# A change to a kernel

A Trainium2 kernel in raw Bass. Each change is traced through the code before it is run; then its result is given, and at the end why.

## The inputs

From the reference program:

~~~python
D_MODEL = 1024
BATCH = 1
SEQ = 256
DEPTH = 2
CHUNK = 64
HEAD_DIM = 64
ATT_HEADS = 8
ATT_KV_HEADS = 2
ATT_GROUP = ATT_HEADS // ATT_KV_HEADS
WINDOW = 128
WIN_CHUNKS = WINDOW // CHUNK
RET_HEADS = 4
RET_QK_DIM = 64
RET_V_DIM = 128
D_ATT = ATT_HEADS * HEAD_DIM
D_KV = ATT_KV_HEADS * HEAD_DIM
D_RQK = RET_HEADS * RET_QK_DIM
D_RET = RET_HEADS * RET_V_DIM
D_MIX = D_ATT + D_RET
D_IN = D_ATT + 2 * D_KV + 2 * D_RQK + 2 * D_RET
SPLIT_POINTS = [D_ATT, D_ATT + D_KV, D_ATT + 2 * D_KV, D_ATT + 2 * D_KV + D_RQK,
                D_ATT + 2 * D_KV + 2 * D_RQK, D_ATT + 2 * D_KV + 2 * D_RQK + D_RET]
N_BUCKETS = 32
MAX_DISTANCE = 128
D_FF = 2816
N_EXPERTS = 8
TOP_K = 2
N_DENSE = (DEPTH + 1) // 2
N_MOE = DEPTH // 2
EPS = 1e-6
NEG = -1e30
kernel_name = "hybrid_swa_sink_retention_moe_block"
f32 = jnp.float32
_drawn_inputs = setup_inputs
def setup_inputs(seed: int = 0) -> dict:
    key = jax.random.key(seed)
    ks = jax.random.split(key, 16)
    nrm = lambda k, shape, scale: jax.random.normal(k, shape, f32) * scale
    return {
        "x": nrm(ks[0], (BATCH, SEQ, D_MODEL), 1.0),
        "ln_mix": 1.0 + nrm(ks[1], (DEPTH, D_MODEL), 0.02),
        "w_in": nrm(ks[2], (DEPTH, D_MODEL, D_IN), D_MODEL ** -0.5),
        "w_out": nrm(ks[3], (DEPTH, D_MIX, D_MODEL), D_MIX ** -0.5),
        "rel_bias_table": nrm(ks[4], (N_BUCKETS, ATT_HEADS), 0.5),
        "sinks": nrm(ks[5], (DEPTH, ATT_HEADS), 1.0),
        "ln_ffn": 1.0 + nrm(ks[6], (DEPTH, D_MODEL), 0.02),
        "ffn_w_gate": nrm(ks[7], (N_DENSE, D_MODEL, D_FF), D_MODEL ** -0.5),
        "ffn_w_up": nrm(ks[8], (N_DENSE, D_MODEL, D_FF), D_MODEL ** -0.5),
        "ffn_w_down": nrm(ks[9], (N_DENSE, D_FF, D_MODEL), D_FF ** -0.5),
        "router_w": nrm(ks[10], (N_MOE, D_MODEL, N_EXPERTS), D_MODEL ** -0.5),
        "exp_w_gate": nrm(ks[11], (N_MOE, N_EXPERTS, D_MODEL, D_FF), D_MODEL ** -0.5),
        "exp_w_up": nrm(ks[12], (N_MOE, N_EXPERTS, D_MODEL, D_FF), D_MODEL ** -0.5),
        "exp_w_down": nrm(ks[13], (N_MOE, N_EXPERTS, D_FF, D_MODEL), D_FF ** -0.5),
        "ln_final": 1.0 + nrm(ks[14], (D_MODEL,), 0.02),
    }
def setup_inputs(seed=0):
    import zlib
    import numpy as np
    out = dict(_drawn_inputs(seed))
    spreads = {}
    factors = {'sinks': 3.158, 'ln_final': 2.878}
    for name, (base, spread) in spreads.items():
        noise = np.random.default_rng([zlib.crc32(name.encode()), seed]).standard_normal(out[name].shape)
        drawn = base * np.exp(spread * noise) if base else spread * noise
        out[name] = __import__('jax').numpy.asarray(drawn.astype(out[name].dtype))
    for name, factor in factors.items():
        out[name] = (out[name] * factor).astype(out[name].dtype)
    return out
~~~

## The kernel

This version passes the check below. Parts that the changes do not touch are left out, as marked.

~~~python
from contextlib import ExitStack
import numpy as np
import concourse.bass as bass
from concourse import mybir
F32 = mybir.dt.float32
F32R = mybir.dt.float32r
I32 = mybir.dt.int32
U32 = mybir.dt.uint32
ALU = mybir.AluOpType
ACT = mybir.ActivationFunctionType
AX = mybir.AxisListType.X
P = 128
SEQ, D_MODEL, DEPTH = 256, 1024, 2
TT = SEQ // P
DK = D_MODEL // P
CHUNK, HEAD_DIM = 64, 64
NCH = SEQ // CHUNK
ATT_HEADS, KV_HEADS = 8, 2
PAIRS = ATT_HEADS // 2
RET_HEADS, RET_V = 4, 128
D_ATT = ATT_HEADS * HEAD_DIM
# ... lines 22 to 24 left out
N_BUCKETS, MAX_DISTANCE = 32, 128
D_FF = 2816
# ... lines 27 to 30 left out
REL = 192
# ... lines 32 to 34 left out
RING = 11
HIGHS, LOWS = 6, 3
IN_N = 256
IN_UNITS = D_IN // IN_N
OUT_UNITS = DK // 2
FC = 256
NJ = D_FF // FC
FT = D_FF // P
GU_UNITS = 2 * NJ
# ... lines 44 to 46 left out
GU_PIECES = 2 * GU_UNITS
MIX_UNITS = IN_UNITS + OUT_UNITS
MIX_PIECES = 2 * MIX_UNITS
# ... lines 50 to 53 left out
NC = len(E_CHUNKS)
GATE_WHOLE = {7: (0, 1), 23: (2, 3), 35: (4,), 43: (5,)}
UP_WHOLE = {15: (0, 1), 31: (2, 3), 39: (4,), 43: (5,)}
TURNED = {17: 0, 18: 1, 33: 2, 34: 3, 41: 4, 45: 5}
# ... lines 58 to 64 stand in the diff
SPREAD_BANKS = (4, 5, 6, 7)
C_ID, C_IOTA, C_TRI, C_ONE, C_DEC = 0, 128, 256, 384, 512
C_COS = C_DEC + RET_HEADS * 256
C_SIN = C_COS + TT * 64
# ... lines 69 to 72 left out
ROWS = 2 * SEQ
# ... lines 74 to 76 left out
def constants():
    c = np.zeros((P, C_ALL), np.float32)
# ... lines 79 to 98 left out
def bucket_rows():
    rel = np.arange(REL) - 127
    half = N_BUCKETS // 2
# ... lines 102 to 117 left out
def trunk(nc, x, ln_mix, w_in, w_out, rel_bias_table, sinks, ln_ffn, ffn_w_gate, ffn_w_up, ffn_w_down,
          router_w, exp_w_gate, exp_w_up, exp_w_down, ln_final, consts, buckets, zeros, out):
    with ExitStack() as ctx:
# ... lines 121 to 158 left out
        x_sb = sb("x_sb", [P, TT, D_MODEL])
        aT_hi = sb("aT_hi", [P, DK, SEQ], F32R)
        aT_lo = sb("aT_lo", [P, DK, SEQ], F32R)
# ... lines 162 to 167 left out
        xg = at("xg", 18432, [P, TT, D_MODEL])
# ... lines 169 to 181 left out
        gain_rows = at("gain_rows", 34816, [4 * DK, P])
        table_sb = at("table_sb", 28672, [N_BUCKETS, ATT_HEADS])
        table_rows = at("table_rows", 28928, [N_BUCKETS, ATT_HEADS, 64])
        bucket_sb = at("bucket_sb", 30976, [N_BUCKETS, REL])
        bias_rows = at("bias_rows", 31744, [P, PAIRS, REL])
# ... lines 187 to 205 left out
        psum = ctx.enter_context(nc.psum_tensor("psum", [P, 8, 512], F32))
        def bank(b):
            return psum[:, b, :]
# ... lines 209 to 222 left out
        def expert_products(q):
            if q < 32:
                k, first = q % 8, 2 * (q // 8 % 2)
# ... lines 226 to 228 left out
        gain_last = cst[:, C_DEC:C_DEC + D_MODEL]
        ident = cst[:, C_ID:C_ID + P]
# ... lines 231 to 233 left out
        scratch = nc.dram_tensor("scratch", [2 * ROWS, D_MODEL], F32, kind="Internal").ap()
        skew = nc.dram_tensor("skew", [ATT_HEADS, 64, REL], F32, kind="Internal").ap()
        first_landed = sem("first_landed")
        raw_landed = [sem(f"raw_landed{s}") for s in range(RING)]
        hi_made = sem("hi_made")
        lo_vec = sem("lo_vec")
        piece_used = sem("piece_used")
        x_landed = [sem(f"x_landed{h}") for h in range(2)]
        i_landed, c_landed, t_landed = sem("i_landed"), sem("c_landed"), sem("t_landed")
        g_landed, gain_turned, gain_ready = sem("g_landed"), sem("gain_turned"), sem("gain_ready")
# ... lines 244 to 246 left out
        rows_ready, rows_done, rows_out = sem("rows_ready"), sem("rows_done"), sem("rows_out")
        xg_made, xg_hi_made, xg_lo_made = sem("xg_made"), sem("xg_hi_made"), sem("xg_lo_made")
# ... lines 249 to 263 left out
        x_added = sem("x_added")
# ... lines 265 to 271 left out
        picked, gathered, g_hi, g_lo = sem("picked"), sem("gathered"), sem("g_hi"), sem("g_lo")
# ... lines 273 to 275 left out
        scratch_cleared, back_landed, back_added = sem("scratch_cleared"), sem("back_landed"), sem("back_added")
        oe_hi_made, oe_lo_made, spread = sem("oe_hi_made"), sem("oe_lo_made"), sem("spread")
        rstd_gathered, rstd_e_made = sem("rstd_gathered"), sem("rstd_e_made")
        out_made0, out_made1, out_written = sem("out_made0"), sem("out_made1"), sem("out_written")
# ... lines 280 to 282 left out
        for layer in range(DEPTH):
# ... lines 284 to 291 left out
        for u, (kind, _, _) in enumerate(front):
# ... lines 293 to 305 left out
        def raw_piece(slot, half):
            return raw[:, slot, half * PIECE:(half + 1) * PIECE]
        def high_part(act, p):
            if p >= FRONT_PIECES:
                return
            if p == 0:
                act.wait_ge(first_landed, 16)
            elif p % 2 == 0 or p == 1:
                act.wait_ge(raw_landed[(p // 2) % RING], front_landed[p // 2])
            if p >= HIGHS:
                act.wait_ge(piece_used, p - HIGHS + 1)
            nc.scalar.activation(high_slot(p), raw_piece((p // 2) % RING, p % 2), ACT.Copy).then_inc(hi_made, 1)
        def low_part(eng, p):
# ... lines 319 to 321 left out
            if p >= LOWS:
                eng.wait_ge(piece_used, p - LOWS + 1)
            eng.tensor_tensor(low_slot(p), raw_piece((p // 2) % RING, p % 2),
                              high_slot(p).bitcast(F32), ALU.subtract).then_inc(lo_vec, 1)
        def high_part_e(act, i, q):
# ... lines 327 to 329 left out
            if q % 2 == 0:
                act.wait_ge(raw_landed[slot], e_total[slot] * i + (front_total[slot] + e_landed[q // 2]))
            act.wait_ge(piece_used, FFN_PIECES * i + (FRONT_PIECES + q - HIGHS + 1))
            nc.scalar.activation(w_hi[:, q % HIGHS, :], raw_piece(slot, q % 2), ACT.Copy).then_inc(hi_made, 1)
        def low_part_e(eng, i, q):
# ... lines 335 to 337 left out
            eng.wait_ge(piece_used, FFN_PIECES * i + (FRONT_PIECES + q - LOWS + 1))
            eng.tensor_tensor(w_lo[:, q % LOWS, :], raw_piece(e_slot[q // 2], q % 2),
                              w_hi[:, q % HIGHS, :].bitcast(F32), ALU.subtract).then_inc(lo_vec, 1)
        block = ctx.enter_context(nc.Block())
        @block.sync
        def _(sp):
            def load(kind, slot, u, gate, up, down):
                if kind == "gu":
                    j, half = u // 2, u % 2
                    dst = raw[:, slot, :].rearrange("p (k g n) -> p k g n", k=4, g=2)
                    for g, w in enumerate((gate, up)):
                        src = w[half * 4 * P:(half + 1) * 4 * P, j * FC:(j + 1) * FC]
                        sp.dma_start(dst[:, :, g, :], src.rearrange("(k p) n -> p k n", p=P)).then_inc(raw_landed[slot], 16)
                else:
                    dst = raw[:, slot, :].rearrange("p (k n) -> p k n", k=2)
                    src = down[u * 2 * P:(u + 1) * 2 * P, :]
                    sp.dma_start(dst, src.rearrange("(k p) n -> p k n", p=P)).then_inc(raw_landed[slot], 16)
# ... lines 355 to 368 stand in the diff
                if u == 4:
                    sp.wait_ge(rows_out, 2)
                    sp.dma_start(skew.rearrange("(p h) q r -> (h q) p r", h=2), bias_rows[:]).then_inc(skew_written, 16)
                if u == 5:
                    sp.wait_ge(skew_written, 16)
                    flat = skew.rearrange("(p h) q r -> h p (q r)", h=2)
                    for h in range(2):
                        src = flat[h, :, 63:63 + 64 * (REL - 1)].rearrange("p (q r) -> q p r", r=REL - 1)[:, :, 0:128]
                        sp.dma_start(bias[64 * h:64 * h + 64, :, :], src).then_inc(bias_landed, 16)
                    sp.dma_start(cst[:, P:C_ALL], consts[:, P:C_ALL]).then_inc(c_landed, 16)
# ... lines 379 to 386 stand in the diff
                elif kind == "out":
                    load("down", slot, v, None, None, w_out[layer])
                else:
                    load(kind, slot, v, ffn_w_gate[0], ffn_w_up[0], ffn_w_down[0])
            def load_expert(i, e):
                for m in range(FFN_UNITS):
                    slot = e_slot[m]
                    q = 2 * (m - RING) + 1
                    sp.wait_ge(lo_vec, FFN_PIECES * i + (FRONT_PIECES + q + 1))
                    if m < 20:
# ... lines 397 to 399 left out
                        dst = raw[:, slot, :].rearrange("p (k n) -> p k n", k=ks)
                        src = w[0, bass.ds(e, 1), row:row + ks * P, col:col + width]
                        sp.dma_start(dst, src.rearrange("e (k p) n -> p (e k) n", p=P)).then_inc(raw_landed[slot], 16)
                    elif m < GU_UNITS:
                        dst = raw[:, slot, :].rearrange("p (k g n) -> p k g n", k=4, g=2)
                        for g, w in enumerate((exp_w_gate, exp_w_up)):
                            src = w[0, bass.ds(e, 1), (m % 2) * 4 * P:(m % 2 + 1) * 4 * P, 2560:D_FF]
                            sp.dma_start(dst[:, :, g, :], src.rearrange("e (k p) n -> p (e k) n", p=P)).then_inc(raw_landed[slot], 16)
                    else:
                        u = m - GU_UNITS
                        dst = raw[:, slot, :].rearrange("p (k n) -> p k n", k=2)
                        src = exp_w_down[0, bass.ds(e, 1), u * 2 * P:(u + 1) * 2 * P, :]
                        sp.dma_start(dst, src.rearrange("e (k p) n -> p (e k) n", p=P)).then_inc(raw_landed[slot], 16)
            with sp.Fori(0, N_EXPERTS) as i:
                load_expert(i, i)
            sp.wait_ge(route_ready, 1)
            n = sp.value_load(passes_i[0:1, 0:1], min_val=1, max_val=2)
            with sp.If(n > 1):
                with sp.Fori(N_EXPERTS, 2 * N_EXPERTS) as i:
# ... lines 419 to 426 stand in the diff
                sp.dma_start(out[0, P:2 * P, cols], y[:, 1, cols]).then_inc(out_written, 16)
            sp.wait_ge(out_written, 48)
        @block.gpsimd
        def _(pool):
            pool.dma_start(sink_all[:], sinks.rearrange("l h -> (l h)").partition_broadcast(P)).then_inc(sinks_landed, 16)
            def rope(layer, part):
# ... lines 433 to 438 left out
                for t in range(TT):
                    src = proj[:, t, u * IN_N:(u + 1) * IN_N].rearrange("p (h d) -> p h d", d=64)
                    dst = proj[:, t, part * IN_N:(part + 1) * IN_N].rearrange("p (h d) -> p h d", d=64)
                    tmp = rope_tmp[:, t * IN_N:(t + 1) * IN_N].rearrange("p (h d) -> p h d", d=64)
                    cos = cst[:, C_COS + 64 * t:C_COS + 64 * (t + 1)].unsqueeze(1).to_broadcast([P, 4, 64])
                    sin = cst[:, C_SIN + 64 * t:C_SIN + 64 * (t + 1)].unsqueeze(1).to_broadcast([P, 4, 64])
                    pool.tensor_tensor(dst, src, cos, ALU.mult).then_inc(pool_links, 1)
                    pool.tensor_tensor(tmp[:, :, 0::2], src[:, :, 1::2], sin[:, :, 0::2], ALU.mult).then_inc(pool_links, 1)
                    pool.tensor_tensor(tmp[:, :, 1::2], src[:, :, 0::2], sin[:, :, 1::2], ALU.mult).then_inc(pool_links, 1)
                    done = TT * (2 * layer + part) + t + 1
                    pool.wait_ge(pool_links, 3 * done)
                    pool.tensor_tensor(dst, dst, tmp, ALU.add).then_inc(roped, 1)
                    pool.wait_ge(roped, done)
# ... lines 452 to 460 stand in the diff
                        pool.wait_ge(skew_written, 16)
                        pool.wait_ge(piece_used, first + 1)
                        pool.memset(score[:, 0, :, 0:64], NEG).then_inc(pad_ready, 1)
                    if s == 7:
                        rope(layer, 0)
                    if s == 9:
                        rope(layer, 1)
# ... lines 468 to 473 stand in the diff
            pool.wait_ge(route_ready, 1)
            n = pool.value_load(passes_i[0:1, 0:1], min_val=1, max_val=2)
            pool.wait_ge(scratch_cleared, 32)
            rows = scratch.rearrange("(m p) d -> m p d", p=P)
            def scatter_pass(r):
                for e in range(LAST):
# ... lines 480 to 482 left out
                    pool.indirect_dma_start(scratch, bass.IndirectOffsetOnAxis(ap=row_e[:, v % 2, j:j + 1], axis=0), oe[:], None,
                                            bounds_check=2 * ROWS - 1, oob_is_err=False).then_inc(scattered, 16)
# ... lines 485 to 488 left out
                    pool.dma_start(back[:], rows[4 * r + m, :, :]).then_inc(back_landed, 16)
            scatter_pass(0)
            with pool.If(n > 1):
                scatter_pass(1)
# ... lines 493 to 505 stand in the diff
                if n == 0:
                    for h in range(2):
                        act.wait_ge(x_landed[h], 16)
                elif n < 4:
                    act.wait_ge(x_added, 4 * n)
                for t in range(TT):
                    nc.scalar.activation(squares[:, t, :], x_sb[:, t, :], ACT.Square,
# ... lines 513 to 516 left out
            def turned_high(n, tiles=range(DK)):
                for k in tiles:
                    if k % 2 == 0:
                        act.wait_ge(h_turned, 4 * n + k // 2 + 1)
                    nc.scalar.activation(aT_hi[:, k, :], turned(n, k), ACT.Copy, scale=gain_of(n, k)).then_inc(h_hi, 1)
            act.wait_ge(gain_turned, 1)
            nc.scalar.activation(gain_col[:], psum[:, 7, 2 * REL:2 * REL + 4 * DK], ACT.Copy).then_inc(gain_ready, 1)
            act.wait_ge(gain_ready, 1)
# ... lines 525 to 537 stand in the diff
                norm_squares(n)
                if layer == 0:
                    high(2)
                norm_root(n)
# ... lines 542 to 548 stand in the diff
                for s in range(MIX_PIECES):
                    if s < IN_PIECES and s % 2 == 1:
                        u = s // 2
                        act.wait_ge(rstd_made, n + 1)
                        act.wait_ge(piece_used, first + 2 * u + 2)
                        if u == COL_K // IN_N:
# ... lines 555 to 558 left out
                        nc.scalar.activation(proj[:, 0, u * IN_N:(u + 1) * IN_N], psum[:, proj_bank(layer, u, 0), 0:IN_N],
                                             ACT.Copy, scale=rstd[:, 2, 0:1]).then_inc(proj_act, 1)
                    if s == 6:
                        act.wait_ge(qk_turned, layer + 1)
                        nc.scalar.activation(q_att[:, :, 0:P], bank(0).rearrange("p (k t) -> p k t", k=4), ACT.Copy).then_inc(qk_ready, 1)
                        nc.scalar.activation(k_att[:], bank(2).rearrange("p (k t) -> p k t", k=2), ACT.Copy).then_inc(qk_ready, 1)
# ... lines 565 to 574 left out
                    if s == PROB_TURN:
                        for c in (0, 1):
                            act.wait_ge(prob_turned, NCH * layer + c + 1)
                            nc.scalar.activation(probT[:, c, :], bank(c), ACT.Copy).then_inc(probT_act, 1)
                    if s == RET_TURN:
                        act.wait_ge(r_turned, 2 * layer + 1)
                        nc.scalar.activation(qk_ret[:, :, 0:P], bank(2).rearrange("p (k t) -> p k t", k=4), ACT.Copy).then_inc(r_ready, 1)
                    if s == 17:
                        act.wait_ge(piece_used, first + IN_PIECES)
# ... lines 584 to 589 left out
                    if s == RET_OUT:
                        for t in range(TT):
                            act.wait_ge(r_out, TT * layer + t + 1)
                            nc.scalar.activation(o_sq[:, t, :], bank(2 + t), ACT.Square).then_inc(r_squared, 1)
# ... lines 594 to 619 left out
                for s in range(FFN_PIECES):
                    j = s // 4
                    if s < GU_PIECES and s % 4 == 3:
                        act.wait_ge(rstd_made, n + 1)
                        for t in range(TT):
                            act.wait_ge(piece_used, first + 4 * j + 4)
# ... lines 626 to 639 left out
            for t in range(TT):
                act.wait_ge(xg_made, t + 1)
                nc.scalar.activation(xg_hi[:, t, :], xg[:, t, :], ACT.Copy).then_inc(xg_hi_made, 1)
# ... lines 643 to 648 left out
            def gather_high(v, b):
                act.wait_ge(gathered, 4 * v + (b + 1))
                nc.scalar.activation(aT_hi[:, 2 * b:2 * b + 2, :], bank(b).rearrange("p (k t) -> p k t", k=2), ACT.Copy).then_inc(g_hi, 1)
            act.wait_ge(route_ready, 1)
            n_pass = act.value_load(passes_i[0:1, 0:1], min_val=1, max_val=2)
            def output_scaled(r, e):
                v, j = e // 2, e % 2
                act.wait_ge(piece_used, FFN_PIECES * (N_EXPERTS * r + e) + (FRONT_PIECES + FFN_PIECES))
# ... lines 657 to 661 left out
            def output_high(r):
                for b in range(2):
                    if b == 0:
                        act.wait_ge(down_half, r + 1)
                    else:
                        act.wait_ge(piece_used, FFN_PIECES * N_EXPERTS * r + (FRONT_PIECES + FFN_PIECES * N_EXPERTS))
                    nc.scalar.activation(oe_hi[:, 512 * b:512 * (b + 1)], bank(6 + b), ACT.Copy).then_inc(oe_hi_made, 1)
            def act_expert(r, e):
# ... lines 670 to 679 left out
                for q in range(FFN_PIECES):
                    for c in GATE_WHOLE.get(q, ()):
                        act.wait_ge(piece_used, FFN_PIECES * i + (FRONT_PIECES + q + 1))
# ... lines 683 to 698 left out
                    high_part_e(act, i, q + HIGHS)
# ... lines 700 to 711 left out
            for half in range(2):
                for t in range(TT):
                    cols = slice(512 * half, 512 * (half + 1))
                    act.wait_ge(x_added, n_pass * 4 + (9 + 2 * half + t))
                    nc.scalar.activation(squares[:, t, cols], x_sb[:, t, cols], ACT.Square,
# ... lines 717 to 725 stand in the diff
            low = lambda p: low_part(dve, p)
            def factor(var, root, scratch, fac):
                link(dve.reciprocal(fac, root))
                link(dve.tensor_tensor(scratch, fac, fac, ALU.mult))
                link(dve.tensor_tensor(scratch, scratch, var, ALU.mult))
                link(dve.tensor_scalar(scratch, scratch, -0.5, 1.5, ALU.mult, ALU.add))
                return dve.tensor_tensor(fac, fac, scratch, ALU.mult)
            def norm_var(n):
                dve.wait_ge(squared, TT * (n + 1))
                dve.tensor_scalar(rstd[:, 0, :], ssum[:], 1.0 / D_MODEL, EPS, ALU.mult, ALU.add).then_inc(var_made, 1)
# ... lines 736 to 739 left out
            def turned_low(n, tiles=range(DK)):
                for k in tiles:
                    dve.wait_ge(h_hi, DK * n + (k | 1) + 1)
                    dve.scalar_tensor_tensor(out=aT_lo[:, k, :], in0=turned(n, k), scalar=gain_of(n, k), in1=aT_hi[:, k, :].bitcast(F32),
                                             op0=ALU.mult, op1=ALU.subtract).then_inc(h_lo, 1)
            def add_to_x(n, banks, last):
                for half in range(2):
                    for t in range(TT):
                        if 2 * half + t < 3:
                            dve.wait_ge(product_out, 3 * n + 2 * half + t + 1)
                        else:
                            dve.wait_ge(piece_used, last + 1)
# ... lines 752 to 757 stand in the diff
                n = 2 * layer
                turned_low(n, range(4))
                low(0 if layer == 0 else first - 1 + LOWS)
# ... lines 761 to 768 stand in the diff
                norm_factor(n)
                if layer == 0:
                    dve.wait_ge(sinks_landed, 16)
                    for h in range(2):
                        rows = slice(64 * h, 64 * h + 64)
                        src = sink_all[rows, :].rearrange("p (l k h) -> p l k h", l=DEPTH, h=2)[:, :, :, h]
                        link(dve.tensor_copy(sinkc[rows, :, :], src))
                    link(dve.tensor_scalar(nsinkc[:], sinkc[:], -1.0, None, ALU.mult))
                for s in range(MIX_PIECES):
                    if s < IN_PIECES and s % 2 == 1:
                        u = s // 2
                        dve.wait_ge(rstd_made, n + 1)
                        dve.wait_ge(piece_used, first + 2 * u + 2)
                        if u == COL_K // IN_N:
                            keys = psum[:, proj_bank(layer, u, 1), 0:128].rearrange("p (h d) -> p h d", h=KV_HEADS)
                            for twice in range(2):
                                dve.tensor_scalar(k_twice[:, 1, :, twice, :], keys, rstd[:, 2, 1:2], None, ALU.mult).then_inc(k_doubled, 1)
                        dve.tensor_scalar(proj[:, 1, u * IN_N:(u + 1) * IN_N], psum[:, proj_bank(layer, u, 1), 0:IN_N],
                                          rstd[:, 2, 1:2], None, ALU.mult).then_inc(proj_vec, 1)
                    if s == 6:
                        dve.wait_ge(qk_turned, layer + 1)
                        dve.tensor_copy(q_att[:, :, P:2 * P], bank(1).rearrange("p (k t) -> p k t", k=4)).then_inc(qk_ready, 1)
# ... lines 791 to 794 left out
                    if s == 7:
                        dve.wait_ge(bias_landed, 32)
                        dve.wait_ge(pad_ready, layer + 1)
                        for c in range(NCH):
                            lo = 64 if c == 0 else 0
                            dve.wait_ge(scored, NCH * layer + c + 1)
                            link(dve.scalar_tensor_tensor(
                                out=score[:, c, :, lo:128], in0=bank(c).rearrange("p (k s) -> p k s", k=PAIRS)[:, :, lo:128],
                                scalar=HEAD_DIM ** -0.5, in1=bias[:, :, lo:128], op0=ALU.mult, op1=ALU.add))
                            cols = slice(c * PAIRS, (c + 1) * PAIRS)
                            link(dve.tensor_reduce(smax[:, cols], score[:, c, :, :], AX, ALU.max))
                            dve.scalar_tensor_tensor(out=nmax[:, cols], in0=smax[:, cols], scalar=-1.0, in1=nsinkc[:, layer, :],
                                                     op0=ALU.mult, op1=ALU.min).then_inc(max_ready, 1)
# ... lines 808 to 811 left out
                    if s == 9:
# ... lines 813 to 815 left out
                        for c0, dst0, src0 in ((1, 0, 0), (1, 64, 64), (0, 0, 64), (0, 64, 0)):
                            for c in (c0, c0 + 2):
                                r = rden[:, c * PAIRS:(c + 1) * PAIRS].unsqueeze(2).to_broadcast([P, PAIRS, 64])
                                dve.tensor_tensor(prob[:, c, :, dst0:dst0 + 64], score[:, c, :, src0:src0 + 64], r,
                                                  ALU.mult).then_inc(prob_ready, 1)
                    if s == PROB_TURN:
                        for c in (2, 3):
                            dve.wait_ge(prob_turned, NCH * layer + c + 1)
                            dve.tensor_copy(probT[:, c, :], bank(c)).then_inc(probT_vec, 1)
                    if s == RET_TURN:
                        dve.wait_ge(r_turned, 2 * layer + 2)
                        dve.tensor_copy(qk_ret[:, :, P:2 * P], bank(3).rearrange("p (k t) -> p k t", k=4)).then_inc(r_ready, 1)
                    if s in RET_SCORE:
                        for h in RET_SCORE[s]:
                            dve.wait_ge(r_scored, RET_HEADS * layer + h + 1)
                            dec = cst[:, C_DEC + 256 * h:C_DEC + 256 * (h + 1)]
                            dve.tensor_tensor(s_ret[:, h, 0:256], psum[:, 2 + h % 2, 0:256], dec, ALU.mult).then_inc(r_decayed, 1)
                            dve.tensor_tensor(s_ret[:, h, 256:384], psum[:, 2 + h % 2, 256:384], dec[:, 0:P], ALU.mult).then_inc(r_decayed, 1)
# ... lines 834 to 841 left out
                    if s == 17:
# ... lines 843 to 845 left out
                        dve.tensor_scalar(rvar[:], rsum[:], 1.0 / RET_V, EPS, ALU.mult, ALU.add).then_inc(rvar_made, 1)
# ... lines 847 to 850 left out
                    if s == 18:
                        dve.wait_ge(rroot_made, layer + 1)
                        link(factor(rvar[:], rroot[:], newton[:, 1, :], rfac[:]))
                        for t in range(TT):
                            g = proj[:, t, COL_RG:COL_RG + 512].rearrange("p (h e) -> p h e", e=RET_V)
                            r = rfac[:, 4 * t:4 * t + 4].unsqueeze(2).to_broadcast([P, RET_HEADS, RET_V])
                            dve.tensor_tensor(g, g, r, ALU.mult).then_inc(yr_made, 1)
# ... lines 858 to 873 left out
                for s in range(FFN_PIECES):
# ... lines 875 to 880 left out
                    if s % 4 == 1 and 1 <= j <= NJ:
                        dve.wait_ge(hidT_hi, j)
                        cols = slice(2 * (j - 1), 2 * j)
# ... lines 884 to 943 left out
            def output_low(r):
                for b in range(2):
                    dve.wait_ge(oe_hi_made, 2 * r + (b + 1))
                    cols = slice(512 * b, 512 * (b + 1))
# ... lines 948 to 952 left out
            def add_output(r):
                dve.wait_ge(back_added, 4 * r + 4)
                for half in range(2):
                    for t in range(TT):
                        dve.wait_ge(spread, 4 * r + (2 * half + t + 1))
                        xs = x_sb[:, t, 512 * half:512 * (half + 1)]
                        dve.scalar_tensor_tensor(out=xs, in0=bank(SPREAD_BANKS[2 * t + half]), scalar=info[:, t, LAST, 1:2], in1=xs,
                                                 op0=ALU.mult, op1=ALU.add).then_inc(x_added, 1)
# ... lines 961 to 963 left out
            for t in range(TT):
                dve.wait_ge(xg_made, t + 1)
                dve.wait_ge(xg_hi_made, t + 1)
                dve.tensor_tensor(xg_lo[:, t, :], xg[:, t, :], xg_hi[:, t, :].bitcast(F32), ALU.subtract).then_inc(xg_lo_made, 1)
# ... lines 968 to 986 left out
            def vec_expert(r, e):
# ... lines 988 to 990 left out
                for q in range(FFN_PIECES):
# ... lines 992 to 995 left out
                    for c in UP_WHOLE.get(q, ()):
                        dve.wait_ge(piece_used, FFN_PIECES * i + (FRONT_PIECES + q + 1))
                        dve.wait_ge(e_gate, NC * i + (c + 1))
                        part = hid_e[:, c % 2, 0:E_CHUNKS[c][1]]
                        dve.scalar_tensor_tensor(out=part, in0=up_chunk(c), scalar=info_e[:, e // 2 % 2, j, 0:1], in1=part,
                                                 op0=ALU.mult, op1=ALU.mult).then_inc(e_hid, 1)
                    if q in TURNED:
# ... lines 1003 to 1005 left out
                        cols = slice(col // P, (col + width) // P)
                        dve.tensor_tensor(heT_lo[:, cols, :], psum[:, 4 + c % 2, 0:width].rearrange("p (k t) -> p k t", t=P),
                                          heT_hi[:, cols, :].bitcast(F32), ALU.subtract).then_inc(e_lo, 1)
# ... lines 1009 to 1015 left out
            with dve.Fori(0, n_pass) as r:
                with dve.If(r > 0):
                    dve.wait_ge(pick_turned, r)
                    dve.tensor_scalar(info[:, :, :, 2], info[:, :, :, 2], float(ROWS), None, ALU.add).then_inc(info_ready, 1)
# ... lines 1020 to 1029 left out
            dve.wait_ge(x_added, n_pass * 4 + 12)
# ... lines 1031 to 1033 left out
            dve.tensor_scalar(rstd[:, 0, :], ssum[:], 1.0 / D_MODEL, EPS, ALU.mult, ALU.add).then_inc(var_made, 1)
# ... lines 1035 to 1037 left out
            for half in range(2):
                cols = slice(512 * half, 512 * (half + 1))
                dve.scalar_tensor_tensor(out=y[:, 1, cols], in0=x_sb[:, 1, cols], scalar=rstd[:, 2, 1:2], in1=gain_last[:, cols],
                                         op0=ALU.mult, op1=ALU.mult).then_inc(out_made1, 1)
        @block.tensor
        def _(pe):
            def turn(dst, src):
# ... lines 1045 to 1056 stand in the diff
                        if n > 0:
                            pe.wait_ge(x_added, 4 * (n - 1) + 2 * half + t + 1)
                        for k in range(4 * half, 4 * half + 4):
# ... lines 1060 to 1065 stand in the diff
                if i is None:
                    pe.wait_ge(hi_made, p + 1)
                else:
                    pe.wait_ge(hi_made, FFN_PIECES * i + (FRONT_PIECES + p + 1))
                for n, (dst, hi, lo, cols, start, stop) in enumerate(products):
# ... lines 1071 to 1073 left out
                    mm(dst, hi, high[:, cols], start, False)
                    mm(dst, lo, high[:, cols], False, False)
                if i is None:
                    pe.wait_ge(lo_vec, p + 1)
                else:
                    pe.wait_ge(lo_vec, FFN_PIECES * i + (FRONT_PIECES + p + 1))
                for n, (dst, hi, lo, cols, start, stop) in enumerate(products):
                    ins = mm(dst, hi, low[:, cols], False, stop)
# ... lines 1082 to 1102 stand in the diff
                        prods, tiles = [], []
                        for k in range(4):
                            for t in range(TT):
                                kk = 4 * half + k
                                toks = slice(t * P, (t + 1) * P)
                                tiles.append(2 * DK * layer + kk + 1)
# ... lines 1109 to 1116 stand in the diff
                            pe.wait_ge(ya_hi, TT * (layer + 1))
                            pe.wait_ge(ya_lo, TT * (layer + 1))
                            pe.wait_ge(proj_act, IN_UNITS * (layer + 1))
                            pe.wait_ge(proj_vec, IN_UNITS * (layer + 1))
# ... lines 1121 to 1123 left out
                        prods = []
                        for half in range(2):
                            for t in range(TT):
                                toks = slice(t * P, (t + 1) * P)
# ... lines 1128 to 1145 stand in the diff
                        for kv in range(KV_HEADS):
                            for t in range(TT):
                                ins = turn(psum[:, 2, kv * SEQ + t * P:kv * SEQ + (t + 1) * P],
                                           k_twice[:, t, kv, :, :].rearrange("p a d -> p (a d)"))
                        ins.then_inc(qk_turned, 1)
                    if s == 7:
                        pe.wait_ge(qk_ready, 3 * (layer + 1))
                        for c in range(NCH):
                            k0, o0 = (0, 64) if c == 0 else ((c - 1) * 64, 0)
                            for p in range(PAIRS):
                                for h in range(2):
                                    rows = slice(64 * h, 64 * h + 64)
                                    ins = mm(psum[rows, c, p * P + o0:(p + 1) * P], q_att[rows, p, c * 64:(c + 1) * 64],
# ... lines 1159 to 1166 left out
                    if s == ATT_OUT:
# ... lines 1168 to 1170 left out
                        for c in range(NCH):
                            for p in range(PAIRS):
                                v0 = (p // 2) * 64
                                for h in range(2):
# ... lines 1175 to 1180 left out
                                    ins = mm(psum[64 * h:64 * h + 64, c // 2, col:col + 64], v,
# ... lines 1182 to 1199 left out
                    if s == RET_OUT:
                        pe.wait_ge(r_decayed, 8 * (layer + 1))
                        for t in range(TT):
                            for h in range(RET_HEADS):
                                dst = psum[:, 2 + t, h * P:(h + 1) * P]
# ... lines 1205 to 1279 left out
            mm(psum[:, 5, 16:24], ones, mask3[:, 0:8], False, True).then_inc(ranked, 1)
            keep_busy(WARM_MARK)
            def gather(count):
                pe.wait_ge(picked, count)
                for part, t in ((0, 0), (0, 1), (1, 0), (1, 1)):
                    if part == 1:
                        pe.wait_ge(xg_lo_made, t + 1)
                    for k in range(DK):
                        dst = psum[:, k // 2, (k % 2) * SEQ:(k % 2 + 1) * SEQ]
# ... lines 1289 to 1300 left out
            def spread_out(o):
                for half in range(2):
                    for t in range(TT):
# ... lines 1304 to 1306 left out
                        cols = slice(512 * half, 512 * (half + 1))
                        b = SPREAD_BANKS[2 * t + half]
                        mm(bank(b), put[:, t * P:(t + 1) * P], oe_hi[:, cols], True, False)
                        mm(bank(b), put[:, t * P:(t + 1) * P], oe_lo[:, cols], False, True).then_inc(spread, 1)
# ... lines 1311 to 1314 left out
            def last_two(i):
                base = FFN_PIECES * i + FRONT_PIECES
                for half in range(2):
                    cols = slice(512 * half, 512 * (half + 1))
                    for q in (FFN_PIECES - 2, FFN_PIECES - 1):
                        if half == 0:
                            pe.wait_ge(hi_made, base + (q + 1))
                        mm(bank(6 + half), heT_hi[:, q - GU_PIECES, :], w_hi[:, q % HIGHS, cols], False, False)
                        mm(bank(6 + half), heT_lo[:, q - GU_PIECES, :], w_hi[:, q % HIGHS, cols], False, False)
                    for q in (FFN_PIECES - 2, FFN_PIECES - 1):
                        if half == 0:
                            pe.wait_ge(lo_vec, base + (q + 1))
                        ins = mm(bank(6 + half), heT_hi[:, q - GU_PIECES, :], w_lo[:, q % LOWS, cols], False, q == FFN_PIECES - 1)
                        if half == 1:
                            ins.then_inc(piece_used, 1)
                        elif q == FFN_PIECES - 1:
                            ins.then_inc(down_half, 1)
            def tensor_expert(r, e):
                i, v, j = N_EXPERTS * r + e, N_PAIRS * r + e // 2, e % 2
                mine = slice(j * P, (j + 1) * P)
                for q in range(FFN_PIECES):
# ... lines 1336 to 1344 stand in the diff
                        pe.wait_ge(e_hid, NC * i + {24: 2, 36: 3}[q])
                    if q < GU_PIECES:
                        prods = [(bank(b), aT_hi[:, k, mine], aT_lo[:, k, mine], cols, k == 0, k == DK - 1)
                                 for b, k, cols in expert_products(q)]
                        piece(q, prods, i=i)
                    else:
                        ft = q - GU_PIECES
                        if ft == 0 and e == LAST:
                            pe.wait_ge(put_ready, r + 1)
                        elif ft == 0 and e > 0:
# ... lines 1355 to 1359 left out
                        for half in range(2):
                            prods.append((bank(6 + half), heT_hi[:, ft, :], heT_lo[:, ft, :],
                                          slice(512 * half, 512 * (half + 1)), ft == 0, ft == FT - 1))
# ... lines 1363 to 1365 left out
                    if q in TURNED:
                        c = TURNED[q]
                        pe.wait_ge(e_hid, NC * i + (c + 1))
                        if c == 0 and e == 0:
                            pe.wait_ge(x_added, 4 * r + 12)
# ... lines 1371 to 1387 left out
            with pe.Fori(0, n_pass) as r:
                with pe.If(r > 0):
                    pe.wait_ge(x_added, 4 * r + 12)
# ... lines 1391 to 1411 left out
~~~

## The check

Each version is built for the chip and then run in the instruction-level simulator with its race detector on. The run must end, and the outputs must be finite and agree with the reference within bounds. A version can fail by a data race, a semaphore race, a deadlock, NaN or inf, wrong values, a read of memory that it has not written, or a refusal by the build. The simulator fills memory that was never written with NaN and refuses most reads of bytes that still belong to an earlier tile.

## Change 1, to the kernel above

~~~diff
--- before.py
+++ after.py
@@ -58,7 +58,7 @@
 PICK_TURN = 20
 EARLY = 3
 WARM_COPY, WARM_CHOICE, WARM_MARK = 2, 10, 5
-START_BUSY, FIRST_BUSY = 8, 6
+START_BUSY = 7
 PROB_TURN, RET_TURN, ATT_OUT, RET_OUT, YR_TURN = 12, 13, 14, 17, 20
 RET_SCORE = {15: (0, 1), 16: (2, 3)}
 EXP_CHUNKS = {7: (0, 1), 8: (2, 3)}
@@ -355,14 +355,9 @@
             def load_x(h):
                 cols = slice(512 * h, 512 * (h + 1))
                 sp.dma_start(x_sb[:, :, cols], x[0, :, cols].rearrange("(t p) d -> p t d", p=P)).then_inc(x_landed[h], 16)
-            def load_first(half):
-                dst = raw_piece(0, half).rearrange("p (k n) -> p k n", k=DK // 2)
-                src = w_in[0, half * 4 * P:(half + 1) * 4 * P, 0:IN_N]
-                sp.dma_start(dst, src.rearrange("(k p) n -> p k n", p=P)).then_inc(raw_landed[0] if half else first_landed, 16)
             load_x(0)
-            load_first(0)
+            sp.dma_start(gain_rows[0:2 * DK, :], ln_mix.rearrange("l (k d) -> (l k) d", d=P)).then_inc(g_landed, 16)
             load_x(1)
-            load_first(1)
             sp.dma_start(table_sb[:], rel_bias_table).then_inc(t_landed, 16)
             for u, (kind, layer, v) in enumerate(front):
                 slot = u % RING
@@ -379,8 +374,12 @@
                 if u >= RING:
                     sp.wait_ge(lo_vec, 2 * (u - RING) + 2)
                 if u == 0:
-                    continue
-                if kind == "in":
+                    for half in range(2):
+                        dst = raw_piece(0, half).rearrange("p (k n) -> p k n", k=DK // 2)
+                        src = w_in[0, half * 4 * P:(half + 1) * 4 * P, 0:IN_N]
+                        sp.dma_start(dst, src.rearrange("(k p) n -> p k n", p=P)).then_inc(
+                            raw_landed[0] if half else first_landed, 16)
+                elif kind == "in":
                     dst = raw[:, slot, :].rearrange("p (k n) -> p k n", k=DK)
                     src = w_in[layer, :, v * IN_N:(v + 1) * IN_N]
                     sp.dma_start(dst, src.rearrange("(k p) n -> p k n", p=P)).then_inc(raw_landed[slot], 16)
@@ -419,8 +418,6 @@
                     load_expert(i, i - N_EXPERTS)
             with sp.Else():
                 pass
-            sp.wait_ge(out_made0, 1)
-            sp.dma_start(out[0, 0:P, :], y[:, 0, :]).then_inc(out_written, 16)
             for half in range(2):
                 cols = slice(512 * half, 512 * (half + 1))
                 sp.wait_ge(out_made1, half + 1)
@@ -452,9 +449,6 @@
             first = 0
             for layer in range(DEPTH):
                 for s in range(MIX_PIECES):
-                    if layer == 0 and s == 5:
-                        for r in range(2):
-                            pool.dma_start(scratch[r * ROWS:(r + 1) * ROWS, :], zeros).then_inc(scratch_cleared, 16)
                     if layer == 0 and s == 3:
                         pool.dma_start(rw_sb[:], router_w[0].rearrange("(k p) e -> p k e", p=P)).then_inc(rw_landed, 16)
                     if s == 5:
@@ -468,6 +462,10 @@
                     if layer == 1 and s == RET_OUT:
                         pool.wait_ge(att_done, 2)
                         pool.dma_start(gain[:], ln_ffn[1].partition_broadcast(P)).then_inc(gain_landed, 16)
+                if layer == 0:
+                    pool.wait_ge(piece_used, first + MIX_PIECES + GU_PIECES // 2)
+                    for r in range(2):
+                        pool.dma_start(scratch[r * ROWS:(r + 1) * ROWS, :], zeros).then_inc(scratch_cleared, 16)
                 first += MIX_PIECES + FFN_PIECES
             pool.wait_ge(xg_made, TT)
             pool.dma_start(gain_last, ln_final.partition_broadcast(P)).then_inc(gain_landed, 16)
@@ -493,13 +491,14 @@
             with pool.Else():
                 pass
             pool.wait_ge(gain_landed, 32)
-            pool.wait_ge(x_added, n * 4 + 11)
-            pool.tensor_tensor(xg[:, 0, :], x_sb[:, 0, :], gain_last, ALU.mult).then_inc(xg_made, 1)
+            for half in range(2):
+                cols = slice(512 * half, 512 * (half + 1))
+                pool.wait_ge(x_added, n * 4 + (9 + 2 * half))
+                pool.tensor_tensor(xg[:, 0, cols], x_sb[:, 0, cols], gain_last[:, cols], ALU.mult).then_inc(xg_made, 1)
         @block.scalar
         def _(act):
             high = lambda p: high_part(act, p)
             act.dma_start(cst[:, 0:P], consts[:, 0:P]).then_inc(i_landed, 16)
-            act.dma_start(gain_rows[0:2 * DK, :], ln_mix.rearrange("l (k d) -> (l k) d", d=P)).then_inc(g_landed, 16)
             act.dma_start(gain_rows[2 * DK:4 * DK, :], ln_ffn.rearrange("l (k d) -> (l k) d", d=P)).then_inc(g_landed, 16)
             act.dma_start(bucket_sb[:], buckets).then_inc(t_landed, 16)
             def norm_squares(n):
@@ -525,13 +524,8 @@
             first = 0
             for layer in range(DEPTH):
                 n = 2 * layer
-                if layer == 0:
-                    turned_high(n, range(2))
-                    high(0)
-                    turned_high(n, range(2, 4))
-                else:
-                    turned_high(n, range(4))
-                    high(first - 1 + HIGHS)
+                turned_high(n, range(4))
+                high(0 if layer == 0 else first - 1 + HIGHS)
                 turned_high(n, range(4, DK))
                 if layer == 0:
                     high(1)
@@ -542,7 +536,7 @@
                 if layer == 0:
                     act.wait_ge(rows_done, 1)
                     for b in range(2):
-                        nc.scalar.activation(bias_rows[:, 2 * b:2 * b + 2, :], psum[:, b, 0:2 * REL].rearrange("p (k r) -> p k r", k=2),
+                        nc.scalar.activation(bias_rows[:, 2 * b:2 * b + 2, :], psum[:, 6 + b, 0:2 * REL].rearrange("p (k r) -> p k r", k=2),
                                              ACT.Copy).then_inc(rows_out, 1)
                     for p in range(3, HIGHS):
                         high(p)
@@ -717,9 +711,12 @@
                                          accum_out=ssum_end[:, half, t:t + 1]).then_inc(squared, 1)
             act.wait_ge(var_made, 5)
             nc.scalar.activation(rstd[:, 1, :], rstd[:, 0, :], ACT.Sqrt).then_inc(root_made, 1)
-            act.wait_ge(xg_made, TT + 1)
+            act.wait_ge(xg_made, TT + 2)
             act.wait_ge(rstd_made, 5)
             nc.scalar.activation(y[:, 0, :], xg[:, 0, :], ACT.Copy, scale=rstd[:, 2, 0:1]).then_inc(out_made0, 1)
+            act.wait_ge(out_made0, 1)
+            act.dma_start(out[0, 0:P, :], y[:, 0, :]).then_inc(out_written, 16)
+            act.wait_ge(out_written, 48)
         @block.vector
         def _(dve):
             link = Chain(dve, vec_links)
@@ -752,6 +749,8 @@
                         xs = x_sb[:, t, 512 * half:512 * (half + 1)]
                         dve.tensor_tensor(xs, bank(banks[2 * t + half]), xs, ALU.add).then_inc(x_added, 1)
             dve.memset(aT_lo[:, DK - 2:DK, :].bitcast(F32), 0.0).then_inc(zeros_made, 1)
+            dve.wait_ge(t_landed, 32)
+            dve.tensor_copy(table_rows[:], table_sb[:].unsqueeze(2).to_broadcast([N_BUCKETS, ATT_HEADS, 64])).then_inc(rows_ready, 1)
             dve.wait_ge(gain_ready, 1)
             first = 0
             for layer in range(DEPTH):
@@ -761,8 +760,6 @@
                 turned_low(n, range(4, DK))
                 if layer == 0:
                     low(1)
-                    dve.wait_ge(t_landed, 32)
-                    dve.tensor_copy(table_rows[:], table_sb[:].unsqueeze(2).to_broadcast([N_BUCKETS, ATT_HEADS, 64])).then_inc(rows_ready, 1)
                 norm_var(n)
                 if layer == 0:
                     low(2)
@@ -1045,12 +1042,11 @@
                 return pe.matmul(dst, src, ident, is_transpose=True, start=True, stop=True, skip_group_check=True)
             def mm(dst, a, b, start, stop):
                 return pe.matmul(dst, a, b, start=start, stop=stop, skip_group_check=True)
-            def turn_h(n, halves=range(2)):
-                for half in halves:
-                    if n == 0 and half == 0:
-                        pe.wait_ge(g_landed, 32)
-                        pe.matmul(psum[:, 7, 2 * REL:2 * REL + 4 * DK], gain_rows[:], ident[0:4 * DK, 0:4 * DK], is_transpose=True,
-                                  start=True, stop=True, skip_group_check=True).then_inc(gain_turned, 1)
+            def multiply_zeros(count):
+                for again in range(count):
+                    mm(bank(4), aT_lo[:, DK - 1, 0:P], aT_lo[:, DK - 2:DK, :].rearrange("p k t -> p (k t)"), True, True)
+            def turn_h(n):
+                for half in range(2):
                     if n == 0:
                         pe.wait_ge(x_landed[half], 16)
                     for t in range(TT):
@@ -1060,6 +1056,11 @@
                             ins = turn(turned(n, k)[:, t * P:(t + 1) * P], x_sb[:, t, k * P:(k + 1) * P])
                             if t == 1 and k % 2 == 1:
                                 ins.then_inc(h_turned, 1)
+                    if n == 0 and half == 0:
+                        pe.wait_ge(g_landed, 32)
+                        pe.matmul(psum[:, 7, 2 * REL:2 * REL + 4 * DK], gain_rows[:], ident[0:4 * DK, 0:4 * DK], is_transpose=True,
+                                  start=True, stop=True, skip_group_check=True).then_inc(gain_turned, 1)
+                        multiply_zeros(3)
             def piece(p, products, i=None, each=False, tiles=None):
                 r = p if i is not None else p - FRONT_PIECES
                 high, low = w_hi[:, r % HIGHS, :], w_lo[:, r % LOWS, :]
@@ -1082,21 +1083,17 @@
                     if each and n < len(products) - 1:
                         ins.then_inc(product_out, 1)
                 ins.then_inc(piece_used, 1)
-            def multiply_zeros(count):
-                for again in range(count):
-                    mm(bank(4), aT_lo[:, DK - 1, 0:P], aT_lo[:, DK - 2:DK, :].rearrange("p k t -> p (k t)"), True, True)
             pe.wait_ge(zeros_made, 1)
             multiply_zeros(START_BUSY)
             pe.wait_ge(i_landed, 16)
-            turn_h(0, (0,))
-            multiply_zeros(FIRST_BUSY)
             first = 0
             for layer in range(DEPTH):
-                if layer == 1:
-                    turn_h(2)
+                turn_h(2 * layer)
                 for s in range(MIX_PIECES):
                     if s < IN_PIECES:
                         u, half = s // 2, s % 2
+                        if s == 2 and layer == 0:
+                            pe.wait_ge(rows_out, 2)
                         if half == 0 and u >= 2:
                             pe.wait_ge(proj_act, IN_UNITS * layer + u - 1)
                             pe.wait_ge(proj_vec, IN_UNITS * layer + u - 1)
@@ -1109,8 +1106,6 @@
                                 prods.append((psum[:, proj_bank(layer, u, t), 0:IN_N], aT_hi[:, kk, toks], aT_lo[:, kk, toks],
                                               slice(k * IN_N, (k + 1) * IN_N), kk == 0, kk == DK - 1))
                         piece(first + s, prods, tiles=tiles if u == 0 else None)
-                        if s == 0 and layer == 0:
-                            turn_h(0, (1,))
                     else:
                         k = s - IN_PIECES
                         if k == 0:
@@ -1128,18 +1123,17 @@
                                 prods.append((bank(4 + 2 * t + half), aT_hi[:, k, toks], aT_lo[:, k, toks],
                                               slice(512 * half, 512 * (half + 1)), k == 0, k == DK - 1))
                         piece(first + s, prods, each=k == DK - 1)
-                    if layer == 0 and s == 1:
+                    if layer == 0 and s == 0:
                         pe.wait_ge(rows_ready, 1)
+                        pe.wait_ge(gain_ready, 1)
                         for p in range(PAIRS):
-                            ins = mm(psum[:, p // 2, (p % 2) * REL:(p % 2 + 1) * REL],
+                            ins = mm(psum[:, 6 + p // 2, (p % 2) * REL:(p % 2 + 1) * REL],
                                      table_rows[:, 2 * p:2 * p + 2, :].rearrange("b h q -> b (h q)"), bucket_sb[:], True, True)
                         ins.then_inc(rows_done, 1)
                     if s == 6:
                         pe.wait_ge(proj_act, IN_UNITS * layer + 3)
                         pe.wait_ge(proj_vec, IN_UNITS * layer + 3)
                         pe.wait_ge(k_doubled, 4 * (layer + 1))
-                        if layer == 0:
-                            pe.wait_ge(rows_out, 2)
                         for t in range(TT):
                             for p in range(PAIRS):
                                 turn(psum[:, t, p * P:(p + 1) * P], proj[:, t, p * P:(p + 1) * P])
@@ -1336,9 +1330,9 @@
                     if e == N_EXPERTS - 1 and q == FFN_PIECES - 2:
                         last_two(i)
                         break
-                    if j == 0 and q in (0, 4, 6):
-                        pe.wait_ge(g_hi, 4 * v + {0: 2, 4: 3, 6: 4}[q])
-                        pe.wait_ge(g_lo, 4 * v + {0: 2, 4: 3, 6: 4}[q])
+                    if j == 0 and q in (0, 2, 4, 6):
+                        pe.wait_ge(g_hi, 4 * v + (q // 2 + 1))
+                        pe.wait_ge(g_lo, 4 * v + (q // 2 + 1))
                     if q in (16, 32, 40):
                         pe.wait_ge(e_gate, NC * i + {16: 2, 32: 3, 40: 4}[q])
                     if q in (24, 36):
~~~

### Trace

**Step 1. Diff, in order.**
- Constants: `START_BUSY, FIRST_BUSY = 8, 6` becomes `START_BUSY = 7`.
- SP: `load_first` goes. Its two DMAs move to `u == 0`, and half of `gain_rows` (`g_landed`) goes ahead of `load_x(1)`.
- SP and ACT tail: the `out[0, 0:P]` store moves to ACT; `out_written`.
- Pool: the scratch clears move from s == 5 to after layer 0's mix loop, behind a `piece_used` wait.
- Pool tail: `xg[:, 0]` is made in two halves, so `xg_made` reaches TT + 2.
- ACT: order of `turned_high` and `high(0)`; `bias_rows` read from banks 6, 7 instead of 0, 1.
- DVE: the `table_rows` copy moves ahead of `gain_ready`.
- PE: `turn_h` loses its halves argument; the gain transpose follows half 0 with three zero matmuls (bank 4); row products go to banks 6, 7 after s == 0; the `rows_out` wait moves to s == 2.
- PE expert: the `g_hi`/`g_lo` waits change from {0: 2, 4: 3, 6: 4} to q // 2 + 1 at q = 0, 2, 4, 6.

**Step 2. Names and loads.** `multiply_zeros` is now defined before `turn_h`. No printed line still uses `FIRST_BUSY`. Slot 0 still gets 16 on `first_landed` and 16 on `raw_landed[0]`, and `high_part` waits `first_landed` for p = 0 and `raw_landed` for p = 1. `g_landed` receives 16 from SP and 16 from ACT, and PE waits 32, reachable only when both are complete.

**Step 3. Table rows.** `table_rows` covers 28928 to 30976, exactly up to `bucket_sb`. Its sources are guarded by `dve.wait_ge(t_landed, 32)`, a pure DMA wait, so nothing circular arises on DVE. PE reads after `rows_ready`.

**Step 4. Could the zero matmuls read `aT_lo[:, 6:8]` while DVE overwrites them?** DVE writes k = 6, 7 only after `h_hi` reaches 8, which needs `h_turned` 4. That increment is on a half 1 transpose, issued after the three zero matmuls. The Trainium skill's TensorE page says matmuls start and complete in program order, so the reads are finished. Bank 4 is first used for results later on the same PE queue.

**Step 5. Startup cycle?** PE turns k 0 to 3, transposes the gain, multiplies zeros, then turns k 4 to 7; it waits only for DMAs. ACT then copies the gain, raises `gain_ready`, makes tiles, `high(0)`, more tiles and `high(1)`. Of these, piece 0 needs tiles 0 to 3 and `high(0)`, plus DVE's tiles 0 to 3 and `low(0)`. After it PE waits `rows_ready` and `gain_ready`, both already independent of PE's later work, and raises `rows_done`. ACT needs `rows_done` after `norm_root(0)`, whose inputs are `squared` and `var_made`. DVE passes `low(1)`, `norm_var`, `low(2)` with p below LOWS, so none waits on `piece_used`. PE passes piece 1 and stops at s == 2 for `rows_out` 2, which ACT supplies. The chain ends.

**Step 6. Banks 6, 7 for row products.** Columns 0 to 383 are written; the gain stood in bank 7 at 384 to 415 and was read before `gain_ready`, which PE now waits for. `start=True` clears bits in banks 6 and 7 only. `proj_bank` is left out; the new `rows_out` wait before u = 1 fits units alternating 4, 5 and 6, 7, but that placement cannot be confirmed. The old `rows_out` wait at s == 6 is subsumed by the one at s == 2.

**Step 7. Scratch clearing.** IN_UNITS = 2304 / 256 = 9, MIX_PIECES = 26, GU_PIECES = 44, so the wait is for 48 pieces, halfway through layer 0's gate and up. Pool has no printed duty in that FFN, so PE can reach 48 without it. `pool.wait_ge(scratch_cleared, 32)` still guards the scatters.

**Step 8. Tail.** The half waits are 4n + 9 and 4n + 11, matching the t = 0 additions in `add_output` order. `xg_made` reaches 2 + 2 = 4, and ACT waits TT + 2 = 4. The store follows `out_made0`; one 16 from ACT and two from SP give 48, awaited by both engines.

**Step 9. Gather waits, operands.** `gather` writes k into `psum[:, k // 2, ...]`: bank 0 holds k = 0, 1, bank 1 holds k = 2, 3, and so on. `gather_high(v, b)` reads `bank(b)` into `aT_hi[:, 2*b:2*b+2]`. For q below 8, `expert_products` has k = q. With v = 0: q = 0 waits 1 and needs tiles 0, 1; q = 2 waits 2; q = 6 waits 4. As SBUF operands these counts are exact.

**Step 10. Gather waits, destinations.** Why did q = 0 previously wait for 2? The products of q = 0 carry `start` true (`k == 0`) and go to `bank(b)`. `first = 2 * (q // 8 % 2)` is 0 for q 0 to 7 and 2 for q 8 to 15. `GATE_WHOLE` finishes chunks 0 and 1 together at q = 7, so q = 0 feeds two chunk banks. The lines yielding b are left out, yet occupancy pins them down: `TURNED` work uses banks 4 and 5 from q = 17 while chunks 2, 3 are accumulating, and the down products use 6 and 7. The first gate pair is therefore banks 0 and 1. The old map agrees: 2 at q = 0 frees both banks.

**Step 11. Is bank 1 ordered another way?** At q = 0 PE passes with `g_hi` = 1 and `g_lo` = 1, meaning only bank 0 has been read. `piece` then waits `hi_made` and issues the high products, bank 1 included, before any `lo_vec` wait. ACT's copy of bank 1 (second `g_hi`) may be pending. Even if the left-out ACT order placed that copy before the high part, `hi_made` is raised by ACT and says nothing about DVE's subtraction, which reads bank 1 for the second `g_lo`. The `g_lo` 2 wait now comes at q = 2, after the q = 0 and q = 1 writes. Thus a PE write with `start=True` and a DVE read of bank 1 have no edge between them. The PSUM page calls two engines on one bank and quadrant at once a collision.

**Step 12. Weighing.** The remaining hunks close, with `proj_bank` unseen. No wait cycle was found. The first fault expected is at the first expert: unordered access to PSUM bank 1, between the gather's readers and the first gate product. The race detector should report it before any wrong output is compared.

Verdict before the run: it fails with a data race (chance of passing: 8 in 100).

### Result

The version failed with a data race.

~~~text
PsumBankConflict: PSUM bank conflict (core 0): PE WRITE(psum) and the earlier Activation READ(psum) both use PSUM bank 1, partitions 0-31, and nothing orders them: the earlier instruction is Activation instruction #290 and engine PE is only synchronized with Activation instructions through #289.
Prior Instruction I-1606 : ACT Activation wait:S[gathered]>=R[Activation_tmp_1603] out=[dt.float32r@aT_hi_set+512:[[2048, 128], [1, 512]]] in=[dt.float32@psum_set+512:[[4096, 128], [1, 512]], 0, 1, 0] func=ActivationFunctionType.Copy  update:S[g_hi]++1
Current Instruction I-11798 :  PE Matmult out=[dt.float32@psum_set+512:[[4096, 128], [1, 512]]] in=[dt.float32r@w_hi_set+512:[[6144, 128], [1, 512]], dt.float32r@aT_hi_set:[[2048, 128], [1, 128]]] start_tensor_calc=True stop_tensor_calc=False tile_size=(128, 128) tile_position=(0, 0) 
~~~

## Trying a fix

Step 11 already found this fault. The Activation read is the copy of bank 1, `aT_hi_set+512`, that raises `g_hi` the second time; the PE write to `psum_set+512` is the first product of q = 0 there. A repair makes q = 0 wait for 2 on both `g_hi` and `g_lo`.

~~~diff
--- before.py
+++ after.py
@@ -1332,6 +1332,6 @@
                         break
                     if j == 0 and q in (0, 2, 4, 6):
-                        pe.wait_ge(g_hi, 4 * v + (q // 2 + 1))
-                        pe.wait_ge(g_lo, 4 * v + (q // 2 + 1))
+                        pe.wait_ge(g_hi, 4 * v + max(2, q // 2 + 1))
+                        pe.wait_ge(g_lo, 4 * v + max(2, q // 2 + 1))
                     if q in (16, 32, 40):
                         pe.wait_ge(e_gate, NC * i + {16: 2, 32: 3, 40: 4}[q])
~~~

The count 2 at q = 0 puts both readers of bank 1 ahead of the first product there, as the passing map did; q = 2 repeats that count, and 3 and 4 stay at q = 4 and 6. No cycle arises, since the earlier kernel waited alike. The risk is a fault in another hunk that would show only later: the left-out `proj_bank`, the scratch clearing or the tail. The run reached the experts, which clears the startup hunks. Chance of passing: 88 in 100.

The patched version passed the check.

The run confirms that the count of 2 at q = 0 closes the fault in the simulator; the patched version was not run on a chip. This is a cure. It gives up the early start of q = 0, and the wait at q = 2 repeats an order already held, so the gather waits now order just what the original map ordered. The forecast says that reaching the experts "clears the startup hunks". It showed only that no race, deadlock, refused read or NaN had stopped the run before that point; wrong but finite values from those hunks, or from `proj_bank`, would show only in the comparison, which the patched version passed.

## Why change 1 failed

The code decides: the wait must cover the readers of every destination bank, as well as the operand tiles. The old map's 2 at q = 0 protected bank 1. That two engines in one bank and quadrant at once is an error comes from the Trainium skill's PSUM page. A chip can be harmed (not run): colliding reads return wrong data, and a start write can replace gathered values before they are copied.

The trace in hindsight. Steps 10 and 11 decided it, and they hold. Step 9 is loose in one place: by its own k = q, the q = 0 products need only tile 0, and tile 1 is needed at q = 1, which the same wait serves. Step 11 puts the DVE read in front; the message names the ACT read, which that step had left as "may be pending". The DVE pair is likely, but its gather lines are left out. Step 10 inferred the bank pair from occupancy and `first`, since the lines of `expert_products` that yield b are left out; the message confirms bank 1. Step 4's "Bank 4 is first used for results later" and step 6's `proj_bank` also rest on left-out lines; the patched version keeps those startup changes and passed, which settles them for the simulator.

To carry over. When a wait before accumulating matmuls is lowered to match the operand tiles they read, also list every PSUM bank their first products overwrite, and check that this wait, or another ordering, covers each engine still reading those banks.
